# A change to a kernel

A Trainium2 kernel in Tile. Each change is traced through the code before it is run; then its result is given, and at the end why.

## The inputs

From the reference program:

~~~python
D_MODEL = 1024
BATCH = 1
SEQ = 1024
DEPTH = 1
D_INNER = 2 * D_MODEL
D_ATTN = D_INNER // 2
D_SSM = D_INNER - D_ATTN
SB_HEAD_DIM = 64
SB_HEADS = D_ATTN // SB_HEAD_DIM
SSM_HEAD_DIM = 64
SSM_HEADS = D_SSM // SSM_HEAD_DIM
SSM_GROUPS = 2
SSM_STATE = 128
CONV_WIDTH = 4
SSD_CHUNK = 128
Q_BLOCK = 128
NORM_EPS = 1e-6
D_XBC = D_SSM + 2 * SSM_GROUPS * SSM_STATE
D_PROJ = 4 * D_ATTN + D_XBC + SSM_HEADS + D_SSM
DT_MIN = 1e-3
DT_MAX = 1e-1
kernel_name = "hybrid_stickbreak_ssd_layer"
_drawn_inputs = setup_inputs
def setup_inputs(seed: int = 0) -> dict:
    key = jax.random.key(seed)
    ks = jax.random.split(key, 16)
    f = jnp.float32
    nrm = jax.random.normal
    x = nrm(ks[0], (BATCH, SEQ, D_MODEL), f)
    c = nrm(ks[1], (BATCH, D_MODEL), f)
    w_ada = nrm(ks[2], (DEPTH, D_MODEL, 3 * D_MODEL), f) * D_MODEL ** -0.5
    b_ada = 0.02 * nrm(ks[3], (DEPTH, 3 * D_MODEL), f)
    norm_in_gain = 1.0 + 0.1 * nrm(ks[4], (DEPTH, D_MODEL), f)
    w_in = nrm(ks[5], (DEPTH, D_MODEL, D_PROJ), f) * D_MODEL ** -0.5
    conv_w = nrm(ks[6], (DEPTH, CONV_WIDTH, D_XBC), f) * CONV_WIDTH ** -0.5
    conv_b = 0.02 * nrm(ks[7], (DEPTH, D_XBC), f)
    dt0 = jnp.exp(jax.random.uniform(ks[8], (DEPTH, SSM_HEADS), f, math.log(DT_MIN), math.log(DT_MAX)))
    dt_bias = dt0 + jnp.log(-jnp.expm1(-dt0))
    a_log = jnp.log(jax.random.uniform(ks[9], (DEPTH, SSM_HEADS), f, 1.0, 16.0))
    d_skip = 1.0 + 0.1 * nrm(ks[10], (DEPTH, SSM_HEADS), f)
    sb_norm_gain = 1.0 + 0.1 * nrm(ks[11], (DEPTH, D_ATTN), f)
    ssm_norm_gain = 1.0 + 0.1 * nrm(ks[12], (DEPTH, D_SSM), f)
    w_out = nrm(ks[13], (DEPTH, D_INNER, D_MODEL), f) * D_INNER ** -0.5
    norm_f_gain = 1.0 + 0.1 * nrm(ks[14], (D_MODEL,), f)
    return {"x": x, "c": c, "w_ada": w_ada, "b_ada": b_ada, "norm_in_gain": norm_in_gain,
            "w_in": w_in, "conv_w": conv_w, "conv_b": conv_b, "dt_bias": dt_bias,
            "a_log": a_log, "d_skip": d_skip, "sb_norm_gain": sb_norm_gain,
            "ssm_norm_gain": ssm_norm_gain, "w_out": w_out, "norm_f_gain": norm_f_gain}
def setup_inputs(seed=0):
    import zlib
    import numpy as np
    out = dict(_drawn_inputs(seed))
    spreads = {}
    factors = {'conv_b': 7.982, 'd_skip': 4.35}
    for name, (base, spread) in spreads.items():
        noise = np.random.default_rng([zlib.crc32(name.encode()), seed]).standard_normal(out[name].shape)
        drawn = base * np.exp(spread * noise) if base else spread * noise
        out[name] = jnp.asarray(drawn.astype(out[name].dtype))
    for name, factor in factors.items():
        out[name] = (out[name] * factor).astype(out[name].dtype)
    return out
~~~

## The kernel

This version passes the check below.

~~~python
from contextlib import ExitStack
import concourse.bass as bass
import concourse.tile as tile
from concourse import mybir
from concourse.masks import make_identity
from concourse._compat import with_exitstack
F32 = mybir.dt.float32
F32R = mybir.dt.float32r
AF = mybir.ActivationFunctionType
ALU = mybir.AluOpType
AX = mybir.AxisListType
P = 128
S = 1024
D = 1024
KT = 8
TB = 8
HALF = 512
DP = 6672
EPS = 1e-6
C_Q, C_K, C_V, C_Z, C_XBC, C_DT, C_ZS = 0, 1024, 2048, 3072, 4096, 5632, 5648
@with_exitstack
def hybrid_layer_kernel(
    ctx: ExitStack,
    tc: tile.TileContext,
    x: bass.AP,
    c: bass.AP,
    w_ada: bass.AP,
    b_ada: bass.AP,
    norm_in_gain: bass.AP,
    w_in: bass.AP,
    conv_w: bass.AP,
    conv_b: bass.AP,
    dt_bias: bass.AP,
    a_log: bass.AP,
    d_skip: bass.AP,
    sb_norm_gain: bass.AP,
    ssm_norm_gain: bass.AP,
    w_out: bass.AP,
    norm_f_gain: bass.AP,
    out: bass.AP,
):
    nc = tc.nc
    V, A, G, T, SP = nc.vector, nc.scalar, nc.gpsimd, nc.tensor, nc.sync
    cp = ctx.enter_context(tc.tile_pool(name="cp", bufs=1))
    hp = ctx.enter_context(tc.tile_pool(name="hp", bufs=1))
    wp = ctx.enter_context(tc.tile_pool(name="wp", bufs=2))
    sp = ctx.enter_context(tc.tile_pool(name="sp", bufs=2))
    dr = ctx.enter_context(tc.tile_pool(name="dr", bufs=1, space=bass.MemoryType.DRAM))
    pj = ctx.enter_context(tc.tile_pool(name="pj", bufs=3, space=bass.MemoryType.PSUM))
    pz = ctx.enter_context(tc.tile_pool(name="pz", bufs=2, space=bass.MemoryType.PSUM))
    pt = ctx.enter_context(tc.tile_pool(name="pt", bufs=2, space=bass.MemoryType.PSUM))
    pv = ctx.enter_context(tc.tile_pool(name="pv", bufs=1, space=bass.MemoryType.PSUM))
    uid = [0]
    def mk(pool, tag, shape, dtype=F32, bufs=None):
        uid[0] += 1
        kw = {} if bufs is None else {"bufs": bufs}
        return pool.tile(shape, dtype, tag=tag, name=f"{tag}_{uid[0]}", **kw)
    def const(name, shape, dtype=F32):
        return cp.tile(shape, dtype, tag=name, name=name)
    def big(dtype=F32):
        return mk(sp, "big", [P, S], dtype, bufs=8)
    def bank(pool, tag):
        return mk(pool, tag, [P, HALF])
    rows = mk(sp, "cbm", [P, 2, P], bufs=2)[:, 0, :]
    G.memset(rows, 0.0)
    A.dma_start(rows[0:8, :], c.rearrange("o (k p) -> (o k) p", p=P))
    A.dma_start(rows[8:24, :], b_ada[:, 0:2048].rearrange("o (k p) -> (o k) p", p=P))
    A.dma_start(rows[24:32, :], norm_in_gain.rearrange("o (k p) -> (o k) p", p=P))
    A.dma_start(rows[32:80, :], conv_w.rearrange("o t (k p) -> (o t k) p", p=P))
    A.dma_start(rows[80:92, :], conv_b.rearrange("o (k p) -> (o k) p", p=P))
    A.dma_start(rows[92:100, :], sb_norm_gain.rearrange("o (k p) -> (o k) p", p=P))
    A.dma_start(rows[100:108, :], ssm_norm_gain.rearrange("o (k p) -> (o k) p", p=P))
    dsk = const("dsk", [8, 2])
    A.dma_start(dsk, d_skip.rearrange("o (k e) -> (o k) e", e=2))
    dsk_rows = const("dsk_rows", [8, P])
    V.tensor_copy(dsk_rows.rearrange("k (e r) -> k e r", e=2),
                  dsk.unsqueeze(2).broadcast_to([8, 2, 64]))
    dtb = const("dtb", [P, 16])
    A.dma_start(dtb, dt_bias.broadcast_to([P, 16]))
    alog = const("alog", [P, 16])
    A.dma_start(alog, a_log.broadcast_to([P, 16]))
    ident = const("ident", [P, P])
    make_identity(nc, ident)
    ones = const("ones", [P, P])
    G.memset(ones, 1.0)
    tri = const("tri", [P, P])
    G.affine_select(out=tri, in_=ones, compare_op=ALU.is_ge, fill=0.0, base=0,
                    pattern=[[1, P]], channel_multiplier=-1)
    trigt = mk(sp, "cbm", [P, 2, P], bufs=2)[:, 0, :]
    G.affine_select(out=trigt, in_=ones, compare_op=ALU.is_gt, fill=0.0, base=0,
                    pattern=[[-1, P]], channel_multiplier=1)
    eps_t = const("eps_t", [P, 2])
    G.memset(eps_t[:, 0:1], EPS)
    G.memset(eps_t[:, 1:2], 4.0 * EPS)
    pr = bank(pv, "pv")
    T.transpose(pr[:, :P], rows, ident)
    cols = const("cols", [P, P])
    V.tensor_copy(cols, pr[:, :P])
    pr = bank(pv, "pv")
    T.transpose(pr[:, :8], dsk_rows, ident[0:8, 0:8])
    dcol = const("dcol", [P, 8])
    V.tensor_copy(dcol, pr[:, :8])
    cw = const("cw", [P, 60])
    V.tensor_scalar_mul(cw, cols[:, 32:92], 0.5)
    cact = const("cact", [P, 8])
    A.activation(cact, cols[:, 0:8], AF.Tanh, scale=0.5)
    V.scalar_tensor_tensor(cact, cact, 1.0, cols[:, 0:8], op0=ALU.add, op1=ALU.mult)
    V.tensor_scalar_mul(cact, cact, 0.5)
    aneg = const("aneg", [P, 16])
    A.activation(aneg, alog, AF.Exp)
    V.tensor_scalar_mul(aneg, aneg, -1.0)
    def run(gen):
        for _ in gen:
            pass
    def chain(*gens):
        for g_ in gens:
            yield from g_
    def weave(*parts, until_first=False):
        live = [[g_, tot, 0.0] for g_, tot in parts]
        head = live[0]
        while live if not until_first else head in live:
            it = min(live, key=lambda z: z[2] / z[1])
            try:
                it[2] += next(it[0])
            except StopIteration:
                live.remove(it)
    h_hi, h_lo = [None] * KT, [None] * KT
    def split_w(raw, hi_ap, lo_ap):
        A.copy(hi_ap, raw)
        G.tensor_tensor(lo_ap, raw, hi_ap.bitcast(F32), op=ALU.subtract)
    def wtile(dtype, tag):
        return mk(wp, tag, [P, S], dtype)
    def load_f(col):
        raw = wtile(F32, "raw")
        SP.dma_start(raw[:, :KT * P].rearrange("p (k f) -> p k f", f=P),
                     w_in[0][:, col:col + P].rearrange("(k p) f -> p k f", p=P))
        return raw
    def split_f(raw):
        n = KT * P
        whi, wlo = wtile(F32R, "whi"), wtile(F32R, "wlo")
        split_w(raw[:, :n], whi[:, :n], wlo[:, :n])
        return whi, wlo
    def mm_f(ps, whi, wlo, k):
        ws = slice(k * P, (k + 1) * P)
        for n, (w, h) in enumerate(((whi, h_hi[k]), (whi, h_lo[k]), (wlo, h_hi[k]))):
            for b in range(2):
                T.matmul(ps[b], w[:, ws], h[:, b * HALF:(b + 1) * HALF],
                         start=(k == 0 and n == 0), stop=(k == KT - 1 and n == 2))
    def inproj_f(col, res):
        whi, wlo = split_f(load_f(col))
        ps = [bank(pj, "pj"), bank(pj, "pj")]
        for k in range(KT):
            mm_f(ps, whi, wlo, k)
            yield 1.3
        res.append(ps)
    def inproj_v(vc, with_dt, v_tiles, dt_raw):
        n = 272 if with_dt else 256
        wts = {}
        for k0, k1 in (((0, 3), (3, 6), (6, 8)) if with_dt else ((0, 4), (4, 8))):
            nk = k1 - k0
            if k0 < 6:
                raw, whi, wlo = wtile(F32, "raw"), wtile(F32R, "whi"), wtile(F32R, "wlo")
            else:
                raw = mk(sp, "th", [P, S], bufs=1)
                whi, wlo = mk(sp, "yo", [P, S], F32R, bufs=2), mk(sp, "yo", [P, S], F32R, bufs=2)
            rv = raw[:, :nk * n].rearrange("p (k f) -> p k f", f=n)
            rs = slice(k0 * P, k1 * P)
            SP.dma_start(rv[:, :, :256], w_in[0][rs, C_V + vc * 256:C_V + (vc + 1) * 256]
                         .rearrange("(k p) f -> p k f", p=P))
            if with_dt:
                SP.dma_start(rv[:, :, 256:272], w_in[0][rs, C_DT:C_DT + 16]
                             .rearrange("(k p) f -> p k f", p=P))
            split_w(raw[:, :nk * n], whi[:, :nk * n], wlo[:, :nk * n])
            for k in range(k0, k1):
                wts[k] = (whi, wlo, slice((k - k0) * n, (k - k0 + 1) * n))
        for i in range(TB):
            ps = bank(pj, "pj")
            ts_ = slice(i * P, (i + 1) * P)
            for k in range(KT):
                whi, wlo, ws = wts[k]
                T.matmul(ps[:, :n], h_hi[k][:, ts_], whi[:, ws], start=(k == 0), stop=False)
                T.matmul(ps[:, :n], h_hi[k][:, ts_], wlo[:, ws], start=False, stop=False)
                T.matmul(ps[:, :n], h_lo[k][:, ts_], whi[:, ws], start=False, stop=(k == KT - 1))
            for j in range(2):
                A.copy(v_tiles[j][:, i * P:(i + 1) * P], ps[:, j * P:(j + 1) * P])
            if with_dt:
                V.tensor_tensor(dt_raw[:, i, :], ps[:, 256:272], dtb, op=ALU.add)
            yield 2.6
    def v_alloc():
        return [mk(sp, "v", [P, S], bufs=3) for _ in range(2)]
    xt = []
    ssq = const("ssq", [P, TB])
    rstd = const("rstd", [P, TB])
    for i in range(TB):
        t = big()
        SP.dma_start(t, x[0, i * P:(i + 1) * P, :])
        xt.append(t)
    def aw_tile(k, s):
        n = 2 * k + s
        if n < 8:
            tag = f"h{'hl'[s]}{7 - k}"
            return hp.tile([P, KT, P], F32, tag=tag, name=f"aw{n}")
        tag, bufs = (("bc", 4), ("v", 3), ("bc", 4), ("v", 3), ("bc", 4), ("v", 3), ("bc", 4), ("be", 3))[n - 8]
        return mk(sp, tag, [P, KT, P], bufs=bufs)
    aws = []
    first = []
    for k in range(KT):
        pair = []
        for s in range(2):
            aw = aw_tile(k, s)
            SP.dma_start(aw, w_ada[0][:, s * D + k * P:s * D + (k + 1) * P]
                         .rearrange("(k p) f -> p k f", p=P))
            pair.append(aw)
        aws.append(pair)
        if k < 2:
            first.append(load_f(C_XBC + (10 if k == 0 else 8) * P))
    for i in range(TB):
        junk = mk(sp, "om", [P, 1028], bufs=2)
        A.activation(junk[:, :S], xt[i], AF.Square, accum_out=ssq[:, i:i + 1])
        A.activation(rstd[:, i:i + 1], ssq[:, i:i + 1], AF.Sqrt, scale=1.0 / D, bias=eps_t[:, 0:1])
        V.reciprocal(rstd[:, i:i + 1], rstd[:, i:i + 1])
        V.tensor_scalar_mul(xt[i], xt[i], rstd[:, i:i + 1])
    shc = const("shc", [P, 8])
    gsc = const("gsc", [P, 8])
    for n in range(2):
        whi, wlo = mk(sp, "sq", [P, S], F32R, bufs=2), mk(sp, "be", [P, S], F32R, bufs=3)
        split_w(first[n], whi, wlo)
        first[n] = (whi, wlo)
    ps_c = [bank(pj, "pj"), bank(pj, "pj")]
    ps_b = [bank(pj, "pj"), bank(pz, "pz")]
    for k in range(KT):
        pa = bank(pv, "pv")
        for kk in range(KT):
            T.matmul(pa[:, 1:2], aws[k][1][:, kk, :], cact[:, kk:kk + 1],
                     start=(kk == 0), stop=(kk == KT - 1))
        acc = mk(sp, "cd", [P, P], bufs=2)
        V.tensor_scalar_mul(acc, aws[k][0][:, 0, :], cact[:, 0:1])
        for kk in range(1, KT):
            V.scalar_tensor_tensor(acc, aws[k][0][:, kk, :], cact[:, kk:kk + 1], acc,
                                   op0=ALU.mult, op1=ALU.add)
        T.matmul(pa[:, 0:1], acc, ones[:, 0:1], start=True, stop=True)
        V.tensor_tensor(shc[:, k:k + 1], pa[:, 0:1], cols[:, 8 + k:9 + k], op=ALU.add)
        V.tensor_tensor(gsc[:, k:k + 1], pa[:, 1:2], cols[:, 16 + k:17 + k], op=ALU.add)
        V.tensor_scalar(gsc[:, k:k + 1], gsc[:, k:k + 1], 1.0, cols[:, 24 + k:25 + k],
                        op0=ALU.add, op1=ALU.mult)
        hh = hp.tile([P, S], F32R, tag=f"hh{k}", name=f"hh{k}")
        hl = hp.tile([P, S], F32R, tag=f"hl{k}", name=f"hl{k}")
        hf = mk(sp, "at", [P, S], bufs=2)
        for hb in range(2):
            ptt = bank(pt, "pt")
            for q in range(4):
                i = hb * 4 + q
                T.transpose(ptt[:, q * P:(q + 1) * P], xt[i][:, k * P:(k + 1) * P], ident)
            sl = slice(hb * HALF, (hb + 1) * HALF)
            A.activation(hf[:, sl], ptt, AF.Identity, scale=gsc[:, k:k + 1], bias=shc[:, k:k + 1])
        V.tensor_copy(hh, hf)
        V.tensor_tensor(hl, hf, hh.bitcast(F32), op=ALU.subtract)
        h_hi[k], h_lo[k] = hh, hl
        mm_f(ps_c, *first[0], k)
        mm_f(ps_b, *first[1], k)
    def conv_post(j, ps, dst):
        u = mk(sp, "om", [P, 1028], bufs=2)
        G.memset(u[:, 0:3], 0.0)
        for b in range(2):
            A.copy(u[:, 3 + b * HALF:3 + (b + 1) * HALF], ps[b])
        V.tensor_scalar(dst, u[:, 3:3 + S], cw[:, 36 + j:37 + j], cw[:, 48 + j:49 + j],
                        op0=ALU.mult, op1=ALU.add)
        for tap in range(2, -1, -1):
            V.scalar_tensor_tensor(dst, u[:, tap:tap + S], cw[:, 12 * tap + j:12 * tap + j + 1],
                                   dst, op0=ALU.mult, op1=ALU.add)
        th = mk(sp, "th", [P, S], bufs=1)
        A.activation(th, dst, AF.Tanh)
        V.scalar_tensor_tensor(dst, th, 1.0, dst, op0=ALU.add, op1=ALU.mult)
    def conv_tile(j, dst):
        res = []
        yield from inproj_f(C_XBC + j * P, res)
        conv_post(j, res[0], dst)
    u_d = dr.tile([KT, P, S], F32, tag="u_d", name="u_d")
    y_d = dr.tile([KT, P, S], F32, tag="y_d", name="y_d")
    sq_s = mk(sp, "sq", [P, S], bufs=2)
    xs = [None] * 8
    Cg, Bg = [None, None], [None, None]
    Cg[0] = mk(sp, "bc", [P, S], bufs=4)
    Bg[0] = mk(sp, "bc", [P, S], bufs=4)
    conv_post(10, ps_c, Cg[0])
    conv_post(8, ps_b, Bg[0])
    v_cur = v_alloc()
    tmp3 = mk(sp, "st", [P, 4, P], bufs=2)
    dt_raw = tmp3[:, 3, :].rearrange("p (i h) -> p i h", h=16)
    run(inproj_v(0, True, v_cur, dt_raw))
    def xs_tiles(js):
        for j in js:
            xs[j] = big()
            yield from conv_tile(j, xs[j])
    def bc_tiles(g):
        Cg[g] = mk(sp, "bc", [P, S], bufs=4)
        yield from conv_tile(10 + g, Cg[g])
        Bg[g] = mk(sp, "bc", [P, S], bufs=4)
        yield from conv_tile(8 + g, Bg[g])
    dt_f = dt_raw.rearrange("p i h -> p (i h)")
    ex = tmp3[:, 0, :]
    V.scalar_tensor_tensor(ex, dt_f, -1.0, dt_f, op0=ALU.mult, op1=ALU.min)
    A.activation(ex, ex, AF.Exp)
    den = tmp3[:, 1, :]
    V.tensor_scalar_add(den, ex, 2.0)
    V.reciprocal(den, den)
    V.tensor_tensor(ex, ex, den, op=ALU.mult)
    usq = den
    V.tensor_tensor(usq, ex, ex, op=ALU.mult)
    ser = tmp3[:, 2, :]
    NT = 10
    V.tensor_scalar(ser, usq, 1.0 / (2 * NT + 1), 1.0 / (2 * NT - 1), op0=ALU.mult, op1=ALU.add)
    for n in range(NT - 2, -1, -1):
        V.tensor_tensor(ser, ser, usq, op=ALU.mult)
        V.tensor_scalar_add(ser, ser, 1.0 / (2 * n + 1))
    V.tensor_tensor(ser, ser, ex, op=ALU.mult)
    dt_t = const("dt_t", [P, TB, 16])
    dt_tf = dt_t.rearrange("p i h -> p (i h)")
    V.tensor_scalar(dt_tf, dt_f, 0.0, None, op0=ALU.max)
    V.scalar_tensor_tensor(dt_tf, ser, 2.0, dt_tf, op0=ALU.mult, op1=ALU.add)
    ld = tmp3[:, 1, :].rearrange("p (i h) -> p i h", h=16)
    ldf = ld.rearrange("p i h -> p (i h)")
    V.tensor_tensor(ld, dt_t, aneg.unsqueeze(1).broadcast_to([P, TB, 16]), op=ALU.mult)
    pr = bank(pt, "pt")
    T.matmul(pr[:, 0:P], tri, ldf, start=True, stop=True)
    T.matmul(pr[:, P:2 * P], trigt, ldf, start=True, stop=True)
    T.matmul(pr[:, 2 * P:3 * P], ldf, tri, start=True, stop=True)
    acum = const("acum", [P, TB, 16])
    V.tensor_copy(acum.rearrange("p i h -> p (i h)"), pr[:, 0:P])
    dte = const("dte", [P, TB, 16])
    A.activation(dte.rearrange("p i h -> p (i h)"), pr[:, P:2 * P], AF.Exp)
    acT = mk(sp, "cbm", [P, 2, P], bufs=2)[:, 0, :]
    V.tensor_copy(acT, pr[:, 2 * P:3 * P])
    acT_d = dr.tile([P, P], F32, tag="acT_d", name="acT_d")
    A.dma_start(acT_d, acT)
    run(xs_tiles(range(0, 4)))
    def ssd_group(g):
        Ct, Bt = Cg[g], Bg[g]
        st = None
        hs = slice(8 * g, 8 * g + 8)
        for ch in range(TB):
            ts_ = slice(ch * P, (ch + 1) * P)
            abc = mk(sp, "be", [P, 8, P], bufs=3)
            r0 = ch * 16 + 8 * g
            A.dma_start(abc, acT_d[r0:r0 + 8, :].unsqueeze(0).broadcast_to([P, 8, P]))
            m = mk(sp, "at", [P, 8, P], bufs=2)
            for h in range(8):
                V.tensor_scalar(m[:, h, :], abc[:, h, :], acum[:, ch, 8 * g + h:8 * g + h + 1], 0.0,
                                op0=ALU.subtract, op1=ALU.min)
            A.activation(m, m, AF.Exp)
            A.activation(abc, abc, AF.Exp)
            cd = mk(sp, "cd", [P, P], bufs=2)[:, 0:8]
            V.tensor_copy(cd, abc[:, :, P - 1])
            pc = bank(pt, "pt")
            T.matmul(pc[:, 0:P], Bt[:, ts_], Ct[:, ts_], start=True, stop=True)
            T.transpose(pc[:, P:2 * P], Bt[:, ts_], ident)
            cbm = mk(sp, "cbm", [P, 2, P], bufs=2)
            V.tensor_tensor(cbm[:, 0, :], pc[:, 0:P], tri, op=ALU.mult)
            V.tensor_copy(cbm[:, 1, :], pc[:, P:2 * P])
            V.tensor_tensor(m, m, cbm[:, 0:1, :].broadcast_to([P, 8, P]), op=ALU.mult)
            px = bank(pt, "pt")
            for j in range(4):
                T.transpose(px[:, j * P:(j + 1) * P], xs[4 * g + j][:, ts_], ident)
            xd = mk(sp, "yo", [P, 2, 8, 64], bufs=2)
            V.tensor_tensor(xd[:, 0], px.rearrange("p (h r) -> p h r", r=64),
                            dt_t[:, ch, hs].unsqueeze(2).broadcast_to([P, 8, 64]), op=ALU.mult)
            py = bank(pz, "pz")
            if ch > 0:
                G.tensor_tensor(abc, abc, Ct[:, ts_].unsqueeze(1).broadcast_to([P, 8, P]), op=ALU.mult)
            for j in range(4):
                for e in range(2):
                    h = 2 * j + e
                    po = py[64 * e:64 * e + 64, j * P:(j + 1) * P]
                    T.matmul(po, xd[:, 0, h, :], m[:, h, :], start=True, stop=(ch == 0))
                if ch > 0:
                    for e in range(2):
                        h = 2 * j + e
                        po = py[64 * e:64 * e + 64, j * P:(j + 1) * P]
                        T.matmul(po, st[:, h, :], abc[:, h, :], start=False, stop=True)
            for j in range(4):
                jj = 4 * g + j
                V.scalar_tensor_tensor(xs[jj][:, ts_], xs[jj][:, ts_], dcol[:, jj:jj + 1],
                                       py[:, j * P:(j + 1) * P], op0=ALU.mult, op1=ALU.add)
            if ch < TB - 1:
                G.tensor_tensor(xd[:, 1], xd[:, 0],
                                dte[:, ch, hs].unsqueeze(2).broadcast_to([P, 8, 64]), op=ALU.mult)
                pst = bank(pv, "pv")
                T.matmul(pst, cbm[:, 1, :], xd[:, 1].rearrange("p h r -> p (h r)"), start=True, stop=True)
                nst = mk(sp, "st", [P, 8, 64], bufs=2)
                psv = pst.rearrange("p (h r) -> p h r", r=64)
                if ch == 0:
                    V.tensor_copy(nst, psv)
                else:
                    V.tensor_tensor(nst, st, cd.unsqueeze(2).broadcast_to([P, 8, 64]), op=ALU.mult)
                    V.tensor_tensor(nst, nst, psv, op=ALU.add)
                st = nst
            yield 3.4
    def gate_ssm(j):
        res = []
        yield from inproj_f(C_ZS + j * P, res)
        ps = res[0]
        th = mk(sp, "th", [P, S], bufs=1)
        for b in range(2):
            sl = slice(b * HALF, (b + 1) * HALF)
            A.activation(th[:, sl], ps[b], AF.Tanh, scale=0.5)
            V.scalar_tensor_tensor(th[:, sl], th[:, sl], 1.0, ps[b], op0=ALU.add, op1=ALU.mult)
        V.tensor_tensor(xs[j], xs[j], th, op=ALU.mult)
        SP.dma_start(u_d[j], xs[j])
        if j == 0:
            A.activation(sq_s, xs[j], AF.Square)
        else:
            sq = mk(sp, "om", [P, 1028], bufs=2)
            A.activation(sq[:, :S], xs[j], AF.Square)
            G.tensor_tensor(sq_s, sq_s, sq[:, :S], op=ALU.add)
    def row_rstd(sq, eps_i, name):
        pr_ = bank(pt, "pt")
        for i in range(TB):
            T.matmul(pr_[:, i:i + 1], sq[:, i * P:(i + 1) * P], ones[:, 0:1], start=True, stop=True)
        r = const(name, [P, TB])
        A.activation(r, pr_[:, 0:TB], AF.Sqrt, scale=1.0 / D, bias=eps_t[:, eps_i:eps_i + 1])
        V.reciprocal(r, r)
        return r
    sq_a_box = []
    def chunks(w):
        if w <= 512:
            return [(0, max(w, 256))]
        if w == 640:
            return [(0, 384), (384, 256)]
        return [(0, 512), (512, w - 512)] if w != 768 else [(0, 512), (512, 256)]
    def qk(p, box):
        qs, k1 = [None, None], [None, None]
        res = []
        yield from inproj_f(C_Q + p * P, res)
        ps = res.pop()
        for e in range(2):
            qs[e] = big(F32R)
        for b in range(2):
            sl = slice(b * HALF, (b + 1) * HALF)
            for e in range(2):
                lo, hi = 64 * e, 64 * e + 64
                ol, oh = 64 * (1 - e), 64 * (1 - e) + 64
                A.copy(qs[e][lo:hi, sl], ps[b][lo:hi, :])
                V.tensor_tensor(qs[e][ol:oh, sl], ps[b][lo:hi, :], qs[e][lo:hi, sl].bitcast(F32),
                                op=ALU.subtract)
        yield from inproj_f(C_K + p * P, res)
        ps = res.pop()
        k2 = mk(sp, "bc", [P, S], F32R, bufs=4)
        for e in range(2):
            k1[e] = big(F32R)
        for b in range(2):
            sl = slice(b * HALF, (b + 1) * HALF)
            for e in range(2):
                lo, hi = 64 * e, 64 * e + 64
                ol, oh = 64 * (1 - e), 64 * (1 - e) + 64
                A.copy(k1[e][lo:hi, sl], ps[b][lo:hi, :])
                V.tensor_copy(k1[e][ol:oh, sl], ps[b][lo:hi, :])
                V.tensor_tensor(k2[lo:hi, sl], ps[b][lo:hi, :], k1[e][lo:hi, sl].bitcast(F32),
                                op=ALU.subtract)
        box[p] = (qs, k1, k2)
    zgs = {}
    def zgate(p):
        res = []
        yield from inproj_f(C_Z + p * P, res)
        ps = res.pop()
        zg = mk(sp, "bc", [P, S], bufs=4)
        for b in range(2):
            sl = slice(b * HALF, (b + 1) * HALF)
            A.activation(zg[:, sl], ps[b], AF.Tanh, scale=0.5)
            V.scalar_tensor_tensor(zg[:, sl], zg[:, sl], 1.0, ps[b], op0=ALU.add, op1=ALU.mult)
        V.tensor_scalar(zg, zg, cols[:, 92 + p:93 + p], 0.5, op0=ALU.mult, op1=ALU.mult)
        zgs[p] = zg
    def attn_block(pav, qs, k1, k2, v_t, i, q):
        W = (i + 1) * P
        ats = []
        for e in range(2):
            lo, hi = 64 * e, 64 * e + 64
            be = mk(sp, "be", [P, S], bufs=3)
            om = mk(sp, "om", [P, 1028], bufs=2)
            G.memset(om[:, W:W + 1], 1.0)
            for (c0, cw_) in chunks(W):
                pzt = bank(pz, "pz")
                T.matmul(pzt[:, :cw_], qs[e][:, i * P:(i + 1) * P], k1[e][:, c0:c0 + cw_],
                         start=True, stop=False)
                T.matmul(pzt[:, :cw_], qs[e][lo:hi, i * P:(i + 1) * P], k2[lo:hi, c0:c0 + cw_],
                         start=False, stop=True)
                use = min(cw_, W - c0)
                A.activation(be[:, c0:c0 + use], pzt[:, :use], AF.Sigmoid, scale=0.125)
                A.activation(om[:, c0:c0 + use], pzt[:, :use], AF.Sigmoid, scale=-0.125)
            G.affine_select(out=be[:, W - P:W], in_=be[:, W - P:W], compare_op=ALU.is_gt,
                            fill=0.0, base=0, pattern=[[-1, P]], channel_multiplier=1)
            G.affine_select(out=om[:, W - P:W], in_=om[:, W - P:W], compare_op=ALU.is_gt,
                            fill=1.0, base=0, pattern=[[-1, P]], channel_multiplier=1)
            omr = om[:, 0:W][:, ::-1]
            V.tensor_tensor_scan(omr, omr, omr, 1.0, op0=ALU.mult, op1=ALU.bypass)
            V.tensor_tensor(be[:, :W], be[:, :W], om[:, 1:W + 1], op=ALU.mult)
            at = mk(sp, "at", [P, S], bufs=2)
            for j0 in range(0, i + 1, 4):
                j1 = min(i + 1, j0 + 4)
                ptt = bank(pt, "pt")
                for j in range(j0, j1):
                    T.transpose(ptt[:, (j - j0) * P:(j - j0 + 1) * P], be[:, j * P:(j + 1) * P], ident)
                if e == 0:
                    A.copy(at[:, j0 * P:j1 * P], ptt[:, :(j1 - j0) * P])
                else:
                    V.tensor_copy(at[:, j0 * P:j1 * P], ptt[:, :(j1 - j0) * P])
            ats.append(at)
            yield 0.35 * (i + 1)
        for j in range(i + 1):
            for e in range(2):
                T.matmul(pav[64 * e:64 * e + 64, q * P:(q + 1) * P],
                         v_t[:, j * P + 64 * e:j * P + 64 * e + 64],
                         ats[e][:, j * P:(j + 1) * P], start=(j == 0), stop=(j == i))
        yield 0.001
    def attn(p, box, v_t):
        qs, k1, k2 = box.pop(p)
        yo = mk(sp, "yo", [P, S], bufs=2)
        if p == 0:
            sq_a_box.append(mk(sp, "sq", [P, S], bufs=2))
        sq_a = sq_a_box[0]
        for hb in (1, 0):
            pav = bank(pv, "pv")
            for q in (3, 2, 1, 0):
                yield from attn_block(pav, qs, k1, k2, v_t, 4 * hb + q, q)
            sl = slice(hb * HALF, (hb + 1) * HALF)
            if p == 0:
                A.activation(sq_a[:, sl], pav, AF.Square)
            else:
                sq = mk(sp, "th", [P, S], bufs=1)
                A.activation(sq[:, sl], pav, AF.Square)
                G.tensor_tensor(sq_a[:, sl], sq_a[:, sl], sq[:, sl], op=ALU.add)
            V.tensor_tensor(yo[:, sl], pav, zgs[p][:, sl], op=ALU.mult)
        SP.dma_start(y_d[p], yo)
    row = {}
    def gate_row():
        gate_b = mk(sp, "sq", [P, S], bufs=2)
        for k in range(KT):
            gw = wtile(F32, "raw")
            SP.dma_start(gw[:, :D], w_ada[0][k * P:(k + 1) * P, 2048:3072])
            if k == 0:
                V.tensor_scalar_mul(gate_b, gw[:, :D], cact[:, 0:1])
            else:
                V.scalar_tensor_tensor(gate_b, gw[:, :D], cact[:, k:k + 1], gate_b,
                                       op0=ALU.mult, op1=ALU.add)
            yield 0.3
        gw = wtile(F32, "raw")
        SP.dma_start(gw[0:1, :D], b_ada[:, 2048:3072])
        V.tensor_tensor(gate_b[0:1, :], gate_b[0:1, :], gw[0:1, :D], op=ALU.add)
        for b in range(2):
            sl = slice(b * HALF, (b + 1) * HALF)
            pg = bank(pj, "pj")
            T.matmul(pg, ones, gate_b[:, sl], start=True, stop=True)
            V.tensor_copy(gate_b[:, sl], pg)
        yield 1.7
        row["gate"] = gate_b
    def load_wout(base, hi_t, lo_t):
        for k in range(KT):
            raw = wtile(F32, "raw")
            SP.dma_start(raw[:, :D], w_out[0][base + k * P:base + (k + 1) * P, :])
            A.copy(hi_t[k], raw[:, :D])
            (G if k % 2 else V).tensor_tensor(lo_t[k], raw[:, :D], hi_t[k].bitcast(F32), op=ALU.subtract)
    def load_y(src, i, gain):
        yr = mk(sp, "at", [P, KT, P], bufs=2) if gain is None else mk(sp, "big", [P, KT, P], bufs=8)
        SP.dma_start(yr, src[:, :, i * P:(i + 1) * P].rearrange("k p t -> p k t"))
        if gain is not None:
            G.tensor_tensor(yr, yr, cols[:, gain:gain + 8].unsqueeze(2).broadcast_to([P, KT, P]), op=ALU.mult)
        yh = wtile(F32R, "whi")[:, :S]
        yl = wtile(F32R, "wlo")[:, :S]
        yf = yr.rearrange("p k t -> p (k t)")
        A.copy(yh, yf)
        V.tensor_tensor(yl, yf, yh.bitcast(F32), op=ALU.subtract)
        return yh, yl
    def outproj(yh, yl, w_h, w_l, res):
        ps = [bank(pj, "pj"), bank(pj, "pj")]
        for k in range(KT):
            ks = slice(k * P, (k + 1) * P)
            for n, (y, w) in enumerate(((yh, w_h[k]), (yh, w_l[k]), (yl, w_h[k]))):
                for b in range(2):
                    T.matmul(ps[b], y[:, ks], w[:, b * HALF:(b + 1) * HALF],
                             start=(k == 0 and n == 0), stop=(k == KT - 1 and n == 2))
            yield 1.3
        res.append(ps)
    t2_d = dr.tile([TB, P, D], F32, tag="t2_d", name="t2_d")
    def out_ssm():
        wo_h = [hp.tile([P, S], F32R, tag=f"hh{k}", name=f"woh{k}") for k in range(KT)]
        wo_l = [hp.tile([P, S], F32R, tag=f"hl{k}", name=f"wol{k}") for k in range(KT)]
        load_wout(1024, wo_h, wo_l)
        for i in range(TB):
            yh, yl = load_y(u_d, i, 100)
            res = []
            yield from outproj(yh, yl, wo_h, wo_l, res)
            ps = res[0]
            t2 = mk(sp, "bc", [P, S], bufs=4)
            SP.dma_start(t2, x[0, i * P:(i + 1) * P, :])
            t3 = mk(sp, "th", [P, S], bufs=1)
            for b in range(2):
                sl = slice(b * HALF, (b + 1) * HALF)
                V.scalar_tensor_tensor(t3[:, sl], ps[b], r_s[:, i:i + 1], row["gate"][:, sl],
                                       op0=ALU.mult, op1=ALU.mult)
            G.tensor_tensor(t2, t2, t3, op=ALU.add)
            SP.dma_start(t2_d[i], t2)
    weave((ssd_group(0), 27.0), (chain(bc_tiles(1), xs_tiles(range(4, 8))), 62.0))
    box = {}
    weave((ssd_group(1), 27.0), (chain(*[gate_ssm(j) for j in range(4)], qk(0, box)), 63.0))
    weave((attn(0, box, v_cur[0]), 25.0),
          (chain(zgate(0), *[gate_ssm(j) for j in range(4, 8)], qk(1, box)), 73.0))
    r_s = row_rstd(sq_s, 1, "r_s")
    for p in range(1, 7):
        v_here = v_cur[p % 2]
        parts, tot = [zgate(p)], 31.0
        if p % 2 == 1:
            v_cur = v_alloc()
            parts.append(inproj_v((p + 1) // 2, False, v_cur, None))
            tot += 21.0
        if p == 2:
            parts.append(gate_row())
            tot += 4.0
        parts.append(qk(p + 1, box))
        weave((attn(p, box, v_here), 25.0), (chain(*parts), tot))
    tail = chain(zgate(7), out_ssm())
    weave((attn(7, box, v_cur[1]), 12.0), (tail, 93.0), until_first=True)
    r_a = row_rstd(sq_a_box[0], 0, "r_a")
    gf_b = mk(sp, "v", [P, S], bufs=3)
    SP.dma_start(gf_b, norm_f_gain.unsqueeze(0).broadcast_to([P, D]))
    slots = [("big", 8)] * 8 + [("bc", 4)] * 4 + [("be", 3)] * 3 + [("v", 3)]
    wa = [mk(sp, t_, [P, S], F32R, bufs=n_) for t_, n_ in slots]
    wa_h, wa_l = wa[0::2], wa[1::2]
    load_wout(0, wa_h, wa_l)
    run(tail)
    fs = const("fs", [P, TB])
    for i in range(TB):
        yh, yl = load_y(y_d, i, None)
        res = []
        run(outproj(yh, yl, wa_h, wa_l, res))
        ps = res[0]
        t2 = mk(sp, "om", [P, 1028], bufs=2)[:, :S]
        SP.dma_start(t2, t2_d[i])
        r = mk(sp, "yo", [P, S], bufs=2)
        for b in range(2):
            sl = slice(b * HALF, (b + 1) * HALF)
            V.scalar_tensor_tensor(r[:, sl], ps[b], r_a[:, i:i + 1], row["gate"][:, sl],
                                   op0=ALU.mult, op1=ALU.mult)
        V.tensor_tensor(r, r, t2, op=ALU.add)
        sq = mk(sp, "th", [P, S], bufs=1)
        A.activation(sq, r, AF.Square, accum_out=fs[:, i:i + 1])
        A.activation(fs[:, i:i + 1], fs[:, i:i + 1], AF.Sqrt, scale=1.0 / D, bias=eps_t[:, 0:1])
        V.reciprocal(fs[:, i:i + 1], fs[:, i:i + 1])
        V.scalar_tensor_tensor(r, r, fs[:, i:i + 1], gf_b, op0=ALU.mult, op1=ALU.mult)
        SP.dma_start(out[0, i * P:(i + 1) * P, :], r)
_INS = ["x", "c", "w_ada", "b_ada", "norm_in_gain", "w_in", "conv_w", "conv_b", "dt_bias", "a_log",
        "d_skip", "sb_norm_gain", "ssm_norm_gain", "w_out", "norm_f_gain"]
_OUTS = [((1, S, D), "float32")]
def kernel(**inputs):
    import numpy as _np
    import concourse.bacc as _bacc
    import concourse.tile as _tile
    from concourse import mybir as _mybir
    from concourse.bass_utils import run_bass_kernel_spmd as _run
    nc = _bacc.Bacc("TRN2", target_bir_lowering=False, num_devices=1)
    arrays, args = {}, []
    for name in _INS:
        a = _np.ascontiguousarray(inputs[name])
        arrays[f"in_{name}_dram"] = a
        args.append(nc.dram_tensor(f"in_{name}_dram", a.shape, _mybir.dt.from_np(a.dtype), kind="ExternalInput").ap())
    for i, (shape, dtype) in enumerate(_OUTS):
        dt = _mybir.dt.from_np(_np.dtype(dtype))
        args.append(nc.dram_tensor(f"out_{i}_dram", shape, dt, kind="ExternalOutput").ap())
    with _tile.TileContext(nc, schedule_with_timeline_sim=True) as tc:
        hybrid_layer_kernel(tc, *args)
    r = _run(nc, [arrays], core_ids=[0])
    got = tuple(r.results[0][f"out_{i}_dram"] for i in range(len(_OUTS)))
    return got[0]
~~~

## The check

Each version is built for the chip and then run in the instruction-level simulator with its race detector on. The run must end, and the outputs must be finite and agree with the reference within bounds. A version can fail by a data race, a semaphore race, a deadlock, NaN or inf, wrong values, a read of memory that it has not written, or a refusal by the build. The simulator fills memory that was never written with NaN and refuses most reads of bytes that still belong to an earlier tile. Tile gives a tile its slot at its first write; tiles of one tag take their slots in the order in which the code first writes them, while other ready work may be reordered; a deadlock over slots is found when the kernel is built.

## Change 1, to the kernel above

~~~diff
--- before.py
+++ after.py
@@ -63,22 +63,22 @@
         return mk(pool, tag, [P, HALF])
     rows = mk(sp, "cbm", [P, 2, P], bufs=2)[:, 0, :]
     G.memset(rows, 0.0)
-    A.dma_start(rows[0:8, :], c.rearrange("o (k p) -> (o k) p", p=P))
-    A.dma_start(rows[8:24, :], b_ada[:, 0:2048].rearrange("o (k p) -> (o k) p", p=P))
-    A.dma_start(rows[24:32, :], norm_in_gain.rearrange("o (k p) -> (o k) p", p=P))
-    A.dma_start(rows[32:80, :], conv_w.rearrange("o t (k p) -> (o t k) p", p=P))
-    A.dma_start(rows[80:92, :], conv_b.rearrange("o (k p) -> (o k) p", p=P))
-    A.dma_start(rows[92:100, :], sb_norm_gain.rearrange("o (k p) -> (o k) p", p=P))
-    A.dma_start(rows[100:108, :], ssm_norm_gain.rearrange("o (k p) -> (o k) p", p=P))
+    G.dma_start(rows[0:8, :], c.rearrange("o (k p) -> (o k) p", p=P))
+    G.dma_start(rows[8:24, :], b_ada[:, 0:2048].rearrange("o (k p) -> (o k) p", p=P))
+    G.dma_start(rows[24:32, :], norm_in_gain.rearrange("o (k p) -> (o k) p", p=P))
+    G.dma_start(rows[32:80, :], conv_w.rearrange("o t (k p) -> (o t k) p", p=P))
+    G.dma_start(rows[80:92, :], conv_b.rearrange("o (k p) -> (o k) p", p=P))
+    G.dma_start(rows[92:100, :], sb_norm_gain.rearrange("o (k p) -> (o k) p", p=P))
+    G.dma_start(rows[100:108, :], ssm_norm_gain.rearrange("o (k p) -> (o k) p", p=P))
     dsk = const("dsk", [8, 2])
-    A.dma_start(dsk, d_skip.rearrange("o (k e) -> (o k) e", e=2))
+    G.dma_start(dsk, d_skip.rearrange("o (k e) -> (o k) e", e=2))
     dsk_rows = const("dsk_rows", [8, P])
     V.tensor_copy(dsk_rows.rearrange("k (e r) -> k e r", e=2),
                   dsk.unsqueeze(2).broadcast_to([8, 2, 64]))
     dtb = const("dtb", [P, 16])
-    A.dma_start(dtb, dt_bias.broadcast_to([P, 16]))
+    G.dma_start(dtb, dt_bias.broadcast_to([P, 16]))
     alog = const("alog", [P, 16])
-    A.dma_start(alog, a_log.broadcast_to([P, 16]))
+    G.dma_start(alog, a_log.broadcast_to([P, 16]))
     ident = const("ident", [P, P])
     make_identity(nc, ident)
     ones = const("ones", [P, P])
@@ -130,10 +130,11 @@
         G.tensor_tensor(lo_ap, raw, hi_ap.bitcast(F32), op=ALU.subtract)
     def wtile(dtype, tag):
         return mk(wp, tag, [P, S], dtype)
+    last_w = [None]
     def load_f(col):
         raw = wtile(F32, "raw")
-        SP.dma_start(raw[:, :KT * P].rearrange("p (k f) -> p k f", f=P),
-                     w_in[0][:, col:col + P].rearrange("(k p) f -> p k f", p=P))
+        last_w[0] = SP.dma_start(raw[:, :KT * P].rearrange("p (k f) -> p k f", f=P),
+                                 w_in[0][:, col:col + P].rearrange("(k p) f -> p k f", p=P))
         return raw
     def split_f(raw):
         n = KT * P
@@ -226,6 +227,7 @@
         whi, wlo = mk(sp, "sq", [P, S], F32R, bufs=2), mk(sp, "be", [P, S], F32R, bufs=3)
         split_w(first[n], whi, wlo)
         first[n] = (whi, wlo)
+    acc_all = mk(sp, "th", [P, S], bufs=1)
     ps_c = [bank(pj, "pj"), bank(pj, "pj")]
     ps_b = [bank(pj, "pj"), bank(pz, "pz")]
     for k in range(KT):
@@ -233,7 +235,7 @@
         for kk in range(KT):
             T.matmul(pa[:, 1:2], aws[k][1][:, kk, :], cact[:, kk:kk + 1],
                      start=(kk == 0), stop=(kk == KT - 1))
-        acc = mk(sp, "cd", [P, P], bufs=2)
+        acc = acc_all[:, k * P:(k + 1) * P]
         V.tensor_scalar_mul(acc, aws[k][0][:, 0, :], cact[:, 0:1])
         for kk in range(1, KT):
             V.scalar_tensor_tensor(acc, aws[k][0][:, kk, :], cact[:, kk:kk + 1], acc,
@@ -254,7 +256,7 @@
             sl = slice(hb * HALF, (hb + 1) * HALF)
             A.activation(hf[:, sl], ptt, AF.Identity, scale=gsc[:, k:k + 1], bias=shc[:, k:k + 1])
         V.tensor_copy(hh, hf)
-        V.tensor_tensor(hl, hf, hh.bitcast(F32), op=ALU.subtract)
+        G.tensor_tensor(hl, hf, hh.bitcast(F32), op=ALU.subtract)
         h_hi[k], h_lo[k] = hh, hl
         mm_f(ps_c, *first[0], k)
         mm_f(ps_b, *first[1], k)
@@ -349,7 +351,7 @@
                                 op0=ALU.subtract, op1=ALU.min)
             A.activation(m, m, AF.Exp)
             A.activation(abc, abc, AF.Exp)
-            cd = mk(sp, "cd", [P, P], bufs=2)[:, 0:8]
+            cd = mk(sp, "cd", [P, 8], bufs=2)
             V.tensor_copy(cd, abc[:, :, P - 1])
             pc = bank(pt, "pt")
             T.matmul(pc[:, 0:P], Bt[:, ts_], Ct[:, ts_], start=True, stop=True)
@@ -511,7 +513,7 @@
                          v_t[:, j * P + 64 * e:j * P + 64 * e + 64],
                          ats[e][:, j * P:(j + 1) * P], start=(j == 0), stop=(j == i))
         yield 0.001
-    def attn(p, box, v_t):
+    def attn(p, box, v_t, late=False):
         qs, k1, k2 = box.pop(p)
         yo = mk(sp, "yo", [P, S], bufs=2)
         if p == 0:
@@ -528,8 +530,19 @@
                 sq = mk(sp, "th", [P, S], bufs=1)
                 A.activation(sq[:, sl], pav, AF.Square)
                 G.tensor_tensor(sq_a[:, sl], sq_a[:, sl], sq[:, sl], op=ALU.add)
-            V.tensor_tensor(yo[:, sl], pav, zgs[p][:, sl], op=ALU.mult)
-        SP.dma_start(y_d[p], yo)
+            if late:
+                A.copy(yo[:, sl], pav)
+            else:
+                V.tensor_tensor(yo[:, sl], pav, zgs[p][:, sl], op=ALU.mult)
+        if late:
+            yos[p] = yo
+        else:
+            SP.dma_start(y_d[p], yo)
+    yos = {}
+    def gate_late(p):
+        yield from zgate(p)
+        V.tensor_tensor(yos[p], yos[p], zgs[p], op=ALU.mult)
+        SP.dma_start(y_d[p], yos[p])
     row = {}
     def gate_row():
         gate_b = mk(sp, "sq", [P, S], bufs=2)
@@ -552,14 +565,15 @@
             V.tensor_copy(gate_b[:, sl], pg)
         yield 1.7
         row["gate"] = gate_b
-    def load_wout(base, hi_t, lo_t):
+    def load_wout(base, hi_t, lo_t, tags=("raw",)):
         for k in range(KT):
-            raw = wtile(F32, "raw")
+            raw = wtile(F32, tags[k % len(tags)])
             SP.dma_start(raw[:, :D], w_out[0][base + k * P:base + (k + 1) * P, :])
             A.copy(hi_t[k], raw[:, :D])
             (G if k % 2 else V).tensor_tensor(lo_t[k], raw[:, :D], hi_t[k].bitcast(F32), op=ALU.subtract)
     def load_y(src, i, gain):
-        yr = mk(sp, "at", [P, KT, P], bufs=2) if gain is None else mk(sp, "big", [P, KT, P], bufs=8)
+        yr = mk(sp, "bc", [P, KT, P], bufs=4)
+        V.tensor_copy(yr[:, 0, 0:1], mark)
         SP.dma_start(yr, src[:, :, i * P:(i + 1) * P].rearrange("k p t -> p k t"))
         if gain is not None:
             G.tensor_tensor(yr, yr, cols[:, gain:gain + 8].unsqueeze(2).broadcast_to([P, KT, P]), op=ALU.mult)
@@ -580,17 +594,23 @@
             yield 1.3
         res.append(ps)
     t2_d = dr.tile([TB, P, D], F32, tag="t2_d", name="t2_d")
+    mark = const("mark", [P, 1])
     def out_ssm():
+        V.tensor_copy(mark, zgs[7][:, 0:1])
         wo_h = [hp.tile([P, S], F32R, tag=f"hh{k}", name=f"woh{k}") for k in range(KT)]
         wo_l = [hp.tile([P, S], F32R, tag=f"hl{k}", name=f"wol{k}") for k in range(KT)]
-        load_wout(1024, wo_h, wo_l)
+        with tc.issue_after(last_w[0].ins):
+            load_wout(1024, wo_h, wo_l, ("raw", "whi", "wlo"))
         for i in range(TB):
-            yh, yl = load_y(u_d, i, 100)
+            with tc.issue_after(last_w[0].ins):
+                yh, yl = load_y(u_d, i, 100)
             res = []
             yield from outproj(yh, yl, wo_h, wo_l, res)
             ps = res[0]
             t2 = mk(sp, "bc", [P, S], bufs=4)
-            SP.dma_start(t2, x[0, i * P:(i + 1) * P, :])
+            V.tensor_copy(t2[:, 0:1], mark)
+            with tc.issue_after(last_w[0].ins):
+                SP.dma_start(t2, x[0, i * P:(i + 1) * P, :])
             t3 = mk(sp, "th", [P, S], bufs=1)
             for b in range(2):
                 sl = slice(b * HALF, (b + 1) * HALF)
@@ -606,7 +626,7 @@
     r_s = row_rstd(sq_s, 1, "r_s")
     for p in range(1, 7):
         v_here = v_cur[p % 2]
-        parts, tot = [zgate(p)], 31.0
+        parts, tot = ([zgate(p)], 31.0) if p < 6 else ([], 21.0)
         if p % 2 == 1:
             v_cur = v_alloc()
             parts.append(inproj_v((p + 1) // 2, False, v_cur, None))
@@ -615,16 +635,19 @@
             parts.append(gate_row())
             tot += 4.0
         parts.append(qk(p + 1, box))
-        weave((attn(p, box, v_here), 25.0), (chain(*parts), tot))
-    tail = chain(zgate(7), out_ssm())
-    weave((attn(7, box, v_cur[1]), 12.0), (tail, 93.0), until_first=True)
+        weave((attn(p, box, v_here, p == 6), 25.0), (chain(*parts), tot))
+    tail = chain(gate_late(6), zgate(7), out_ssm())
+    weave((attn(7, box, v_cur[1]), 55.0), (tail, 104.0), until_first=True)
     r_a = row_rstd(sq_a_box[0], 0, "r_a")
     gf_b = mk(sp, "v", [P, S], bufs=3)
     SP.dma_start(gf_b, norm_f_gain.unsqueeze(0).broadcast_to([P, D]))
-    slots = [("big", 8)] * 8 + [("bc", 4)] * 4 + [("be", 3)] * 3 + [("v", 3)]
+    slots = [("big", 8)] * 8 + [("v", 3)] * 2 + [("be", 3)] * 3 + [("at", 2)] * 2 + [("sq", 2)]
     wa = [mk(sp, t_, [P, S], F32R, bufs=n_) for t_, n_ in slots]
+    for w_ in wa[10:]:
+        V.tensor_copy(w_[:, 0:2], r_a[:, 0:2])
     wa_h, wa_l = wa[0::2], wa[1::2]
-    load_wout(0, wa_h, wa_l)
+    with tc.issue_after(last_w[0].ins):
+        load_wout(0, wa_h, wa_l)
     run(tail)
     fs = const("fs", [P, TB])
     for i in range(TB):
@@ -633,6 +656,7 @@
         run(outproj(yh, yl, wa_h, wa_l, res))
         ps = res[0]
         t2 = mk(sp, "om", [P, 1028], bufs=2)[:, :S]
+        V.tensor_copy(t2[:, 0:1], r_a[:, i:i + 1])
         SP.dma_start(t2, t2_d[i])
         r = mk(sp, "yo", [P, S], bufs=2)
         for b in range(2):
~~~

### Trace

1. The hunks in order.
- Ten small loads (`rows`, `dsk`, `dtb`, `alog`) move from `A.dma_start` to `G.dma_start`.
- `load_f` stores its DMA in `last_w[0]`.
- `acc_all` takes one `th` tile (bufs 1), and `acc` becomes its 128-column slice k in place of a `cd` tile.
- `hl` is subtracted on `G`.
- `cd` shrinks to `[P, 8]`.
- `attn` gets `late`, with `yos` and `gate_late`.
- `load_wout` gets `tags`.
- `load_y` takes `bc` and a one-column write from `mark`.
- `out_ssm` writes `mark` and uses `issue_after`; its `t2` also gets a `mark` column.
- `zgate(6)` moves into the tail, and the weave weights become 55 and 104.
- `slots` becomes big 8, v 2, be 3, at 2, sq 1, with a two-column write into `wa[10:]`.
- The final `t2` gets a one-column write from `r_a`.

2. Small loads on GpSimd. The Trainium skill's DMA page makes these SWDGE transfers, with cast and accumulate allowed there and transpose refused. These are plain fp32 copies with contiguous last dimensions, and source broadcasts may repeat. `G.memset(rows, 0.0)` comes first and overlaps each load of `rows`. Could a load land before the memset? Both touch one tile, so the write-after-write is tracked and gets a semaphore. `T.transpose(pr[:, :P], rows, ident)` waits for all seven, and rows 108 to 127 keep the zeros. Closed.

3. `acc_all`. Trip k=0 writes columns 0:128, k=3 writes 384:512, k=7 writes 896:1024. `V.tensor_scalar_mul(acc, aws[k][0][:, 0, :], ...)` writes the whole slice before the accumulating reads, and the matmul reads `acc` only. No unwritten column is read. The next `th` tile is in `conv_post(10, ps_c, Cg[0])`, after the loop, and it needs only the k=7 matmul to finish. Does anything inside the loop take `th`? `aw_tile` uses hh, hl, bc, v and be; `hf` uses at; `first` uses sq and be. None does, so one slot suffices.

4. `hl` on GpSimd reads `hf` and `hh.bitcast(F32)`, both SBUF, and writes an F32R SBUF tile. GpSimd may not touch PSUM, and no operand is there. The arithmetic is the same subtraction as in `split_w`. The `hf` tile now frees after the G read; `mm_f` waits for `hl` as a tracked read. Closed.

5. `cd`. `V.tensor_copy(cd, abc[:, :, P - 1])` writes [P, 8], and `cd.unsqueeze(2)` reads those eight. The two buffers shrink from 512 to 32 bytes per partition, while `mark` adds one small constant. Total space falls.

6. `late` for p=6. `A.copy(yo[:, sl], pav)` fills 512:1024 and then 0:512. `yos[6] = yo` is set when `attn(6)` ends, and that weave runs both parts to the end. `gate_late(6)` is first advanced afterwards, so the name exists. `yos = {}` is also executed before any body of `attn` or `gate_late`. The product `yos[p] * zgs[p]` equals the old `pav * zg`, and `sq_a` still comes from `pav`. The DMA to `y_d[6]` is traced before `load_y(y_d, ...)`.

7. Does `attn(7)` meet a missing `zgs[7]`? Each head of block i yields 0.35(i+1). For hb=1, i = 7, 6, 5, 4 gives 0.7·(8+7+6+5) = 18.2. The ratio is 18.2/55 = 0.331, so the tail has advanced to about 34.4 of 104. `gate_late(6)` ends at 8·1.3 = 10.4 and `zgate(7)` at 20.8. `zgs[7]` exists before its first read.

8. Where does the tail stand when attention ends? 25.2/55·104 is about 47.7. `out_ssm` began at 20.8; tile 0 ended at 31.2, tile 1 at 41.6, and tile 2 is suspended inside `outproj`. It resumes in `run(tail)`, after the `wa` tiles have been traced. It holds `whi`, `wlo` and two `pj` banks. `row_rstd` uses `pt`, and `load_wout(0, ...)` takes only `raw`. No held resource is requested between.

9. `bc`, four slots. The late order is zg5, k2(6), k2(7), zg6, zg7, yr0, t2_0, yr1, t2_1. zg5 and k2(6) free with attentions 5 and 6, zg6 after the multiply in `gate_late`. While attention 7 runs, k2(7) and zg7 stay, leaving two slots for yr and t2. yr_i frees after the two split instructions; t2_i frees after its store. Could t2_0 wait for attention while attention waits for `bc`? Attention 7 allocates no `bc` tile and leaves two slots for yr and t2, so no cycle through this tag. `mark` needs zg7 only, which depends on `zgate(7)`.

10. `th`, one slot. From the yields the order is t3_0 (tail 31.2), sq of hb=1 (34.4), t3_1 (41.6), sq of hb=0 (47.7), t3_2. t3_0 depends on `outproj` 0, `r_s` and `row["gate"]`, none of which needs attention 7. The sq of hb=1 needs t3_0 released by `G.tensor_tensor(t2, t2, t3, ...)`, then t3_1 follows. Each wait points backwards in code order.

11. `yo`, two slots: yo(5), yo(6), yo(7). yo(6) stays until the `gate_late` store, and yo(7) takes the slot of yo(5). The last loop's `r` comes after both. Closed.

12. `issue_after(last_w[0].ins)`. When `out_ssm` starts, the last `load_f` is the one for `zgate(7)`, already traced. Every later SP DMA in a block gets an edge to that earlier DMA, which waits for nothing in `out_ssm`. No `yield` lies inside a `with`, so the context does not leak into attention. The weights' temporary F32 tiles in `whi` and `wlo` come after `zgate(7)`'s tiles in those tags; eight trips alternate raw, whi, wlo, and then `yh` and `yl` follow. Each temporary frees after its two readers, and both destination tags, hh and hl, wait only for the projection matmuls.

13. `wa`: 8+2+3+2+1 = 16 tiles, as `wa_h` and `wa_l` need 8 each. `v`: `gf_b` plus two fills three, with attention 7 finished in code order. `be` three and `at` two are free after attention, and `load_y` no longer uses `at`. `sq`: `gate_b` stays live and `sq_a` frees after `row_rstd`, so exactly one slot remains. `big` is wholly free since `load_y` left it. The writes to `wa[10:]` use `r_a[:, 0:2]`, whose eight columns are written; `load_wout` later overwrites every column.

14. The column writes into yr and the two `t2` tiles are [P, 1] against [P, 1], fp32 in SBUF. The following DMA covers the whole tile; the overlap orders it after the copy. The reader then waits on the DMA. `mark` is written at the start of `out_ssm`, before the first `load_y`. `t2_d[i]` is stored for all i by the end of `run(tail)`.

15. Weighing. No fault was found. The riskiest access is `wa[15]` in the `sq` slot beside the live gate; `r_a = row_rstd(sq_a_box[0], 0, "r_a")` is the last reader of the tile it replaces, and that closes it. The next risk is the `th` and `bc` interleaving in the tail, where every wait points to earlier code. The forecast is a pass, with the remaining doubt on a slot cycle in the reordered tail.

Verdict before the run: it passes the check (chance of passing: 88 in 100).

### Result

The version passed the check.

## Why change 1 passed

A near version deadlocked:

~~~text
DeadlockException: Deadlock detected!
Tile big_1490_9549 (needed by I-9550, InstDMACopy from kernel.py::575) is waiting for a slot of tag 'big' of pool 'sp' (bufs=8); all of that tag's slots are held by big_1464_9476, big_1465_9477, big_1466_9478, big_1467_9479, big_1468_9480, big_1469_9481, big_1470_9482, big_1471_9483.
Tile bc_1488_9542 (needed by I-9543, InstDMACopy from kernel.py::608) is waiting for a slot of tag 'bc' of pool 'sp' (bufs=4); all of that tag's slots are held by bc_1472_9484, bc_1473_9485, bc_1474_9486, bc_1475_9487.
[cut]
~~~

From that version to this one (the hunks that bear on the fault; 5 others are left out):

~~~diff
--- before.py
+++ after.py
@@ -572,5 +573,6 @@
             (G if k % 2 else V).tensor_tensor(lo_t[k], raw[:, :D], hi_t[k].bitcast(F32), op=ALU.subtract)
     def load_y(src, i, gain):
-        yr = mk(sp, "at", [P, KT, P], bufs=2) if gain is None else mk(sp, "big", [P, KT, P], bufs=8)
+        yr = mk(sp, "bc", [P, KT, P], bufs=4)
+        V.tensor_copy(yr[:, 0, 0:1], mark)
         SP.dma_start(yr, src[:, :, i * P:(i + 1) * P].rearrange("k p t -> p k t"))
         if gain is not None:
@@ -637,6 +642,8 @@
     gf_b = mk(sp, "v", [P, S], bufs=3)
     SP.dma_start(gf_b, norm_f_gain.unsqueeze(0).broadcast_to([P, D]))
-    slots = [("big", 8)] * 8 + [("bc", 4)] * 4 + [("be", 3)] * 3 + [("v", 3)]
+    slots = [("big", 8)] * 8 + [("v", 3)] * 2 + [("be", 3)] * 3 + [("at", 2)] * 2 + [("sq", 2)]
     wa = [mk(sp, t_, [P, S], F32R, bufs=n_) for t_, n_ in slots]
+    for w_ in wa[10:]:
+        V.tensor_copy(w_[:, 0:2], r_a[:, 0:2])
     wa_h, wa_l = wa[0::2], wa[1::2]
     with tc.issue_after(last_w[0].ins):
~~~

It holds because the tail is unfinished when the `wa` weights get their slots, and no tag they take is one the tail still needs.

With weights 55.0 and 104.0, attention 7 ends with its tail near 47.7 of 104, so `out_ssm` is suspended inside `outproj` for tile 2. The `wa` tiles are traced next, then `run(tail)`. They stay live until the last loop's `outproj`, which comes after the whole tail.

Here `slots` takes `big`, `v`, `be`, `at` and one `sq`. In SBUF the remaining tail tiles take `bc` (`yr`, `t2`), `th`, `whi` and `wlo`.

The near version shows the break. Its `wa` held all eight `big` slots (big_1464 to big_1471) and all four `bc` slots (bc_1472 to bc_1475). Tile bc_1488, likely the suspended trip's `t2`, and big_1490, likely the next `load_y`, waited for them. The numbers fit a suspension inside `outproj`: eight numbers lie between the last `wa` tile, 1479, and bc_1488, as many as `load_wout` takes. They do not say which trip it was, and the near version's weights are not printed. That tiles of one tag are placed in code order comes from the check's text, and that held slots block a later tile comes from the message; that a slot frees only after its tile's last access is how Tile releases tiles.

Two edits decide: `slots` without `bc`, and `yr = mk(sp, "bc", [P, KT, P], bufs=4)` off `big`. In the first kernel the same `slots` were protected by weights 12.0 and 93.0: 25.2/12·93 is about 195, so the tail had ended before `wa`.

On a chip. No chip run of this version is shown, and a pass in the simulator leaves that open.

The trace in hindsight. The forecast was right. Steps 8 and 13 decided it: step 8 places the suspension inside `outproj` of tile 2, and the tile numbers in the near message fit a suspension inside `outproj` without naming the trip, and step 13 notes that "`big` is wholly free since `load_y` left it". The account stays incomplete. It never says that `wa` gave up `bc`, and step 9 follows `bc` through attention 7 only, not past the `wa` tiles. Step 15 ranks the `sq` slot as riskiest, while the near run broke on `big` and `bc`. The pass settles the doubt over a slot cycle in the tail for this build. Whether the `mark` and `r_a` column writes are needed is not run.

To carry over. When new weave weights leave a generator suspended across a block of long-lived tiles, list the tags that its remaining trips still take, and check that the block does not hold every slot of any of them.
